# A change to a kernel

A Trainium2 kernel in raw Bass. Each change is traced through the code before it is run; then its result is given, and at the end why.

## The inputs

From the reference program:

~~~python
D_MODEL = 2048
BATCH = 1
SEQ = 512
DEPTH = 1
DEC_BATCH = 8
DEC_SEQ = 16
PAST_LEN = 256
CHUNK = 64
GLA_HEADS = 4
GLA_DK = D_MODEL // 2
GLA_DV = D_MODEL
GLA_DK_HEAD = GLA_DK // GLA_HEADS
GLA_DV_HEAD = GLA_DV // GLA_HEADS
GLA_GATE_RANK = 16
GLA_GATE_NORM = 16.0
CONV_CH = D_MODEL // 2
CONV_WIDTH = 31
PEER_HEADS = 8
PEER_NKEYS = 128
PEER_EXPERTS = PEER_NKEYS * PEER_NKEYS
PEER_DQ = 256
PEER_DQ_HALF = PEER_DQ // 2
PEER_TOPK = 16
PEER_BLOCK = 128
EPS = 1e-6
IN_WIDTHS = (GLA_DK, GLA_DK, GLA_DV, GLA_DV, GLA_GATE_RANK, 2 * CONV_CH, D_MODEL, D_MODEL)
D_IN = GLA_DK * 2 + GLA_DV * 2 + GLA_GATE_RANK + 2 * CONV_CH + 2 * D_MODEL
kernel_name = 'hybrid_gla_conformer_peer_stream_step'
_drawn_inputs = setup_inputs
def setup_inputs(seed: int = 0) -> dict:
    key = jax.random.key(seed)
    ks = jax.random.split(key, 32)
    D = D_MODEL
    L = DEPTH
    def nrm(k, shape, s):
        return jax.random.normal(k, shape, jnp.float32) * s
    return {
        'x_prompt': nrm(ks[0], (BATCH, SEQ, D), 1.0),
        'x_sample': nrm(ks[1], (DEC_BATCH, DEC_SEQ, D), 1.0),
        'state_gla': nrm(ks[2], (L, DEC_BATCH, GLA_HEADS, GLA_DK_HEAD, GLA_DV_HEAD), 0.1),
        'cache_conv': nrm(ks[3], (L, DEC_BATCH, CONV_WIDTH - 1, CONV_CH), 0.5),
        'c_prompt': nrm(ks[4], (BATCH, D), 1.0),
        'c_sample': nrm(ks[5], (DEC_BATCH, D), 1.0),
        'w_ada': nrm(ks[6], (L, D, 6 * D), 0.5 * D ** -0.5),
        'b_ada': nrm(ks[7], (L, 6 * D), 0.02),
        'g_pre_mix': 1.0 + nrm(ks[8], (L, D), 0.02),
        'g_post_mix': 1.0 + nrm(ks[9], (L, D), 0.02),
        'w_in': nrm(ks[10], (L, D, D_IN), D ** -0.5),
        'w_alpha_up': nrm(ks[11], (L, GLA_GATE_RANK, GLA_DK), GLA_GATE_RANK ** -0.5),
        'b_alpha': nrm(ks[12], (L, GLA_DK), 0.1),
        'g_gla_out': 1.0 + nrm(ks[13], (L, GLA_DV_HEAD), 0.02),
        'w_gla_o': nrm(ks[14], (L, GLA_DV, D), GLA_DV ** -0.5),
        'w_dw': nrm(ks[15], (L, CONV_WIDTH, CONV_CH), CONV_WIDTH ** -0.5),
        'b_dw': nrm(ks[16], (L, CONV_CH), 0.02),
        'g_conv_ln': 1.0 + nrm(ks[17], (L, CONV_CH), 0.02),
        'b_conv_ln': nrm(ks[18], (L, CONV_CH), 0.02),
        'w_conv_o': nrm(ks[19], (L, CONV_CH, D), CONV_CH ** -0.5),
        'w_out': nrm(ks[20], (L, D, D), D ** -0.5),
        'g_pre_ffn': 1.0 + nrm(ks[21], (L, D), 0.02),
        'g_post_ffn': 1.0 + nrm(ks[22], (L, D), 0.02),
        'w_pq': nrm(ks[23], (L, D, PEER_HEADS * PEER_DQ), D ** -0.5),
        'k_sub1': nrm(ks[24], (L, PEER_NKEYS, PEER_DQ_HALF), PEER_DQ_HALF ** -0.5),
        'k_sub2': nrm(ks[25], (L, PEER_NKEYS, PEER_DQ_HALF), PEER_DQ_HALF ** -0.5),
        'u_exp': nrm(ks[26], (L, PEER_EXPERTS, D), D ** -0.5),
        'v_exp': nrm(ks[27], (L, PEER_EXPERTS, D), 0.25),
    }
def setup_inputs(seed=0):
    import zlib
    import numpy as np
    out = dict(_drawn_inputs(seed))
    spreads = {}
    factors = {'g_gla_out': 2.719, 'b_conv_ln': 2.904, 'g_post_ffn': 8.0}
    for name, (base, spread) in spreads.items():
        noise = np.random.default_rng([zlib.crc32(name.encode()), seed]).standard_normal(out[name].shape)
        drawn = base * np.exp(spread * noise) if base else spread * noise
        out[name] = __import__('jax').numpy.asarray(drawn.astype(out[name].dtype))
    for name, factor in factors.items():
        out[name] = (out[name] * factor).astype(out[name].dtype)
    return out
~~~

## The kernel

This version passes the check below. Parts that the changes do not touch are left out, as marked.

~~~python
import itertools
from contextlib import ExitStack, contextmanager
import numpy as np
import concourse.bass as bass
from concourse import mybir
F32 = mybir.dt.float32
F32R = mybir.dt.float32r
U32 = mybir.dt.uint32
ALU = mybir.AluOpType
ACT = mybir.ActivationFunctionType
AX = mybir.AxisListType
P = 128
D = 2048
NP_TOK = 512
STREAMS = 8
ST_TOK = 16
NTOK = NP_TOK + STREAMS * ST_TOK
TT = NTOK // P
TP = NP_TOK // P
KD = D // P
NSEQ = 1 + STREAMS
# ... lines 22 to 30 left out
TAPS = 31
HIST = TAPS - 1
PH = 8
NKEY = 128
TOPK = 16
SLOTS = PH * TOPK
EPS = 1e-6
GATE_NORM = 16.0
NCOL = 512
QK = 4
QPC = KD // QK
# ... lines 42 to 47 left out
K_ID, K_CUMP, K_RESTP, K_CUMS, K_RESTS, K_ONES, K_TRI, K_IOTA = (P * n for n in range(8))
K_INDP = 8 * P
K_INDS = K_INDP + 2
# ... lines 51 to 53 left out
DN = ND * P
GT = tuple(range(ND, TT))
UNIT = 1024
# ... lines 57 to 77 left out
        self.eng, self.sem, self.base, self.n = eng, sem, 0, 0
    def mark(self, ins):
        ins.then_inc(self.sem, 1)
        self.n += 1
        return ins
# ... lines 83 to 85 left out
        self.outer, self.before = (self.base, self.n), self.base + self.n
# ... lines 87 to 95 left out
def _build(nc, a, stack):
    stage_sems = []
    def sem(name):
        stage_sems.append(nc.alloc_semaphore(name))
        return stage_sems[-1]
    @contextmanager
    def stage():
        before = len(stage_sems)
# ... lines 104 to 108 left out
    def dram(name, shape, dt=F32):
        return nc.dram_tensor(name, shape, dt).ap()
    def sb(st, name, shape, dt=F32):
        return st.enter_context(nc.sbuf_tensor(name, shape, dt))
    d_mod = dram("d_mod", (NSEQ, 6 * D))
    d_mod2t = dram("d_mod2t", (P, 2 * KD * 10))
    d_qin, d_kin, d_kout = (dram(n, (NTOK, DK)) for n in ("d_qin", "d_kin", "d_kout"))
    d_v, d_r = dram("d_v", (NTOK, DV)), dram("d_r", (NTOK, DV))
    d_gates = dram("d_gates", (NTOK, 2 * D))
    d_u = dram("d_u", (NTOK, CC))
    d_mb, d_m, d_mix = (dram(n, (NTOK, D)) for n in ("d_mb", "d_m", "d_mix"))
    d_x2, d_h2 = (dram(n, (NTOK, D)) for n in ("d_x2", "d_h2"))
    d_decay = dram("d_decay", (P, DK // P, 2 * TP + STREAMS))
    d_w = dram("d_w", (NKEY, P, DN))
# ... lines 123 to 128 stand in the diff
    sb(stack, "act_area", [P, 2 * TT * KD * P])
    half = 4 * TT * KD * P
    act_hi = nc.alloc_sbuf_tensor_at("act_hi", [P, TT, KD, P], F32R, offset=area)
    act_lo = nc.alloc_sbuf_tensor_at("act_lo", [P, TT, KD, P], F32R, offset=area + half)
    main_scope = stack.enter_context(ExitStack())
    w_in_st = sb(main_scope, "w_stage", [P, QPC, QK, NCOL])
    split_at = -(-nc.sbuf_base // 32) * 32
    w_hi = sb(main_scope, "w_hi", [P, 2, QK, NCOL], F32R)
    w_lo = sb(main_scope, "w_lo", [P, 2, QK, NCOL], F32R)
    ps = stack.enter_context(nc.psum_tensor("ps", [P, 8, NCOL], F32))
    ident = kc[:, K_ID:K_ID + P]
# ... lines 140 to 157 left out
    def load_quarter(sp, c, q, src):
        sp.wait_ge(w_split, c * QPC + (q + 1))
        sp.dma_start(w_in_st[:, q], src).then_inc(w_landed[q], 16)
# ... lines 161 to 167 left out
    def split_lo(dve, c, q):
        dve.wait_ge(w_hi_done, c * QPC + (q + 1))
        dve.tensor_tensor(w_lo[:, q % 2], w_in_st[:, q], w_hi[:, q % 2].bitcast(F32),
                          ALU.subtract).then_inc(w_split, 1)
# ... lines 172 to 175 left out
    def multiply_chunk(pe, c, g, quarters=QPC, q0=0, between=None, beside=None, block_ready=None):
        for q in range(quarters):
            pe.wait_ge(w_split, c * QPC + (q0 + q + 1 + QPC))
            for t in range(TT):
                if q == 0:
                    pe.wait_ge(bank_free, g * TT + (t + 1))
                for kk in range(QK):
                    k = q * QK + kk
                    if block_ready is not None and t == 0:
                        pe.wait_ge(block_ready, k + 1)
                    at = (slice(None), t, k)
                    mm = product(pe, ps[:, t], (act_hi[at], act_lo[at]),
                                 (w_hi[:, (q0 + q) % 2, kk], w_lo[:, (q0 + q) % 2, kk]),
                                 k == 0, k == quarters * QK - 1)
# ... lines 190 to 193 left out
                if beside:
                    beside(q, t)
            if between:
# ... lines 197 to 212 stand in the diff
        s_c, s_b, s_csplit, s_modout = sem("s_c"), sem("s_b"), sem("s_csplit"), sem("s_modout")
        s_csig, mod_read = sem("s_csig"), sem("mod_read")
        s_g9, x_in = sem("n1_g9"), [sem(f"n1_x{t}") for t in range(TT)]
# ... lines 216 to 218 left out
        gain_done, mt_ready, mt_taken = sem("n1_gain"), sem("n1_mtready"), sem("n1_mttaken")
        m2_ready, m2_taken, m2_clear = sem("n2_mtready"), sem("n2_mttaken"), sem("n2_mtclear")
        h_prompt, h_sample, h_hi = sem("n1_prompt"), sem("n1_sample"), sem("n1_hi")
        half_hi, half_lo, half_used = sem("ada_hi"), sem("ada_lo"), sem("ada_used")
# ... lines 223 to 249 stand in the diff
                rows_k = x_t[:, TP, k].rearrange("p (j n) -> p j n", j=STREAMS)
                by_stream = [mod_t[:, m, k, 1:NSEQ].unsqueeze(2).broadcast_to([P, STREAMS, ST_TOK]) for m in range(2)]
# ... lines 252 to 265 stand in the diff
            act.wait_ge(s_c, 16)
            act.activation(c_sig[:], c_in[:], ACT.Sigmoid).then_inc(s_csig, 1)
            def extras(c):
# ... lines 269 to 275 left out
                t = c - SCALE0
# ... lines 277 to 279 left out
                t = c - TURN0 - 1
                if 0 <= t < TT:
                    for g in range(4):
                        act.wait_ge(xt_ready, 4 * t + g + 1)
                        act.activation(x_t[:, t, 4 * g:4 * g + 4].rearrange("p k n -> p (k n)"), ps[:, 4 + g],
# ... lines 285 to 293 stand in the diff
                        act.wait_ge(xt_taken, GROUPS)
                    act.activation(x_t[:, 0:TP, k], x_t[:, 0:TP, k], ACT.Identity, scale=mod_t[:, 1, k, 0:1],
                                   bias=mod_t[:, 0, k, 0:1]).then_inc(h_prompt, 1)
# ... lines 297 to 300 left out
            for c in range(NA):
# ... lines 302 to 311 left out
            act.wait_ge(half_used, 2 * QPC * NA - 2)
            act.sem_inc(w_hi_done, NA * QPC)
            split_hi(act, NA, 0, 0)
        @block.vector
# ... lines 316 to 334 stand in the diff
                    dve.wait_ge(x_squared, TT)
                    dve.tensor_scalar(nss[:, 1], nss[:, 0], 1.0 / D, EPS, ALU.mult, ALU.add).then_inc(x_var, 1)
                if c == TT + 1:
                    dve.wait_ge(x_std, 1)
                    dve.reciprocal(nss[:, 3], nss[:, 2]).then_inc(x_rstd, 1)
                if c == MT - 1:
                    dve.wait_ge(s_g9, 16)
                    dve.wait_ge(mod_read, 8)
                    dve.scalar_tensor_tensor(out=mod[:, D:2 * D], in0=mod[:, D:2 * D], scalar=1.0, in1=g9[:],
                                             op0=ALU.add, op1=ALU.mult).then_inc(gain_done, 1)
                if c == MT + 1:
                    dve.wait_ge(mt_ready, 1)
# ... lines 347 to 359 stand in the diff
                if c == NA - 1:
                    dve.wait_ge(m2_ready, 1)
                    dve.wait_ge(h_prompt, KD)
                    dve.wait_ge(h_sample, 2 * KD)
                    dve.tensor_copy(mod_t[:].rearrange("p m k s -> p (m k s)"), ps[:, 3, 0:2 * KD * 10]
# ... lines 365 to 372 stand in the diff
                dve.wait_ge(half_hi, n + 1)
                q = n // 2 % QPC
                dve.tensor_tensor(half_of(w_lo, n), w_in_st[:, q, n % 2 * QH:(n % 2 + 1) * QH],
                                  half_of(w_hi, n).bitcast(F32),
                                  ALU.subtract).then_inc(w_split if n % 2 else half_lo, 1)
            low_half(0)
            low_half(1)
            for c in range(NA):
# ... lines 381 to 383 left out
                if c < NA - 1:
# ... lines 385 to 388 left out
            split_lo(dve, NA, 0)
        @block.tensor
        def _(pe):
            pe.sem_inc(w_used, 1 + NA * (QPC - 1))
            pe.sem_inc(acc_done, 1)
            pe.sem_inc(bank_free, TT)
            pe.wait_ge(s_csplit, 1)
            pe.wait_ge(s_const, 16)
            for c in range(NA):
                for j in range(2 * QPC):
# ... lines 399 to 405 left out
                    for kk in range(QH):
                        k = j * QH + kk
                        mm = product(pe, ps[0:NSEQ + 1, c % 2], (c_hi[:, k], c_lo[:, k]),
                                     (half_of(w_hi, n)[:, kk], half_of(w_lo, n)[:, kk]), k == 0, k == KD - 1)
                    mm.then_inc(half_used, 1)
                if c == NA - 1:
                    pe.wait_ge(half_used, 2 * QPC * NA)
                    pe.sem_inc(acc_done, NA)
                t = c - TURN0
# ... lines 415 to 423 left out
                if c == MT:
                    pe.wait_ge(gain_done, 1)
                    for m in range(2 * KD):
                        mm = pe.transpose(ps[:, 2, 10 * m:10 * m + NSEQ], mod[:, m * P:(m + 1) * P],
# ... lines 428 to 434 stand in the diff
                                          kc[0:NSEQ, K_ID:K_ID + NSEQ])
                    mm.then_inc(m2_ready, 1)
    chunks = NA
    sums = 0
    acc_base = 1 + NA
    t_count = [0]
    def transpose_group(pe, G, g, src):
        pe.wait_ge(t_taken, G + 1)
        for j in range(4):
            mm = pe.transpose(ps[:, 4 + g, j * P:(j + 1) * P], src[:, j * P:(j + 1) * P], ident)
# ... lines 445 to 449 left out
    def take_lo(dve, G, g, t):
        dve.wait_ge(t_hi, G + 1)
        dve.tensor_tensor(act_lo[:, bass.ds(t, 1), 4 * g:4 * g + 4].rearrange("p o j n -> p (o j n)"),
                          ps[:, 4 + g],
                          act_hi[:, bass.ds(t, 1), 4 * g:4 * g + 4].rearrange("p o j n -> p (o j n)").bitcast(F32),
                          ALU.subtract).then_inc(t_taken, 1)
    t_groups = 0
    NHALF = DK // NCOL
    c_q0 = NA
# ... lines 459 to 468 left out
    at = np.cumsum([0, NTOK, HIST + NP_TOK, STREAMS * (HIST + ST_TOK), NP_TOK, NTOK - NP_TOK, TAPS + 1]).tolist()
# ... lines 470 to 476 left out
    with stage() as (st, block):
# ... lines 478 to 531 left out
        def _(pool):
# ... lines 533 to 548 left out
            with pool.Fori(0, NHALF) as i:
# ... lines 550 to 553 left out
                pool.dma_start(d_decay[:, bass.ds(i * QK, QK), :], decay[:]).then_inc(s_decay, 16)
# ... lines 555 to 579 left out
        def _(pe):
# ... lines 581 to 587 left out
            def small(i, n):
# ... lines 589 to 596 left out
                elif n < NM - 1:
                    t, rest = (n - TT) // 2, (n - TT) % 2
                    pe.wait_ge(la_done, i * TT + (t + 1))
                    at = (K_RESTP if rest else K_CUMP) if t < TP else (K_RESTS if rest else K_CUMS)
                    mm = pe.matmul(small_bank(n), kc[:, at:at + P], la[:, t], start=True, stop=True)
                else:
                    for j in range(QK):
                        for t in range(TT):
                            w, at = (2, K_INDP) if t < TP else (STREAMS, K_INDS)
# ... lines 606 to 636 left out
        def _(act):
# ... lines 638 to 645 left out
            def small(i, n):
                act.wait_ge(m_ready, i * NM + (n + 1))
                src = small_bank(n)
# ... lines 649 to 655 left out
                elif n < NM - 1:
                    t, rest = (n - TT) // 2, (n - TT) % 2
                    if rest:
                        act.activation(e_rest[:, t], src, ACT.Exp, scale=1.0 / GATE_NORM).then_inc(m_free, 1)
                    else:
                        act.wait_ge(kout_free, i * TT + TT)
                        lk.mark(act.activation(e_pos[:, t], src, ACT.Exp, scale=1.0 / GATE_NORM))
                        act.activation(e_neg[:, t], src, ACT.Exp, scale=-1.0 / GATE_NORM).then_inc(m_free, 1)
# ... lines 664 to 710 left out
        def _(dve):
# ... lines 712 to 714 left out
            dve.tensor_tensor(lr_lo[:], lr_st, lr_hi[:].bitcast(F32), ALU.subtract).then_inc(s_lrs, 1)
            def small(i, n):
                if n < TT:
                    dve.wait_ge(s_soft, i * TT + (n + 1))
                    dve.scalar_tensor_tensor(out=la[:, n], in0=small_bank(n), scalar=0.0, in1=la[:, n],
                                             op0=ALU.min, op1=ALU.subtract).then_inc(la_done, 1)
# ... lines 721 to 806 left out
    with stage() as (st, block):
# ... lines 808 to 891 left out
        def _(dve):
            lk = link(dve, "dve")
            def lo(k):
                dve.wait_ge(s_yhi, k + 1)
                dve.tensor_tensor(act_lo[:, :, k], y_all[:, k].rearrange("p (t n) -> p t n", t=TT),
                                  act_hi[:, :, k].bitcast(F32), ALU.subtract).then_inc(s_ylo, 1)
            for k in range(CT):
                dve.tensor_tensor(y_all[:, k], y_all[:, k], mean, ALU.subtract).then_inc(s_cent, 1)
# ... lines 900 to 934 left out
    HALVES = 2 * TP + 2 * STREAMS
    with stage() as (st, block):
# ... lines 937 to 970 left out
        def _(sp):
            def load(T):
# ... lines 973 to 978 left out
                for n, src in enumerate((d_qin, d_kin, d_kout)):
                    sp.dma_start(qk[:, T % NS, n], src[rows_t, h * DKH:(h + 1) * DKH]).then_inc(s_in[T % NS], 16)
# ... lines 981 to 984 left out
            sp.dma_start(g_out[:], a["g_gla_out"].broadcast_to([P, DVH])).then_inc(s_gout, 16)
# ... lines 986 to 1149 left out
        def _(dve):
            dve.memset(q_diag_s[:], 0.0).then_inc(s_clear, 1)
            dve.wait_ge(s_dec, 16)
            def mask(T):
# ... lines 1154 to 1156 left out
                if T % TT == TP:
                    dve.tensor_tensor(att[:, T % 2], ps[:, 1, 0:P], kc[:, K_CUMS:K_CUMS + P], ALU.mult).then_inc(at_taken, 1)
# ... lines 1159 to 1196 left out
            def low_turned_o(T):
                h, t = TILES[T]
                at = act_hi[:, t, 4 * h:4 * h + 4].rearrange("p j n -> p (j n)").bitcast(F32)
                dve.wait_ge(ot_hi, T + 1)
                dve.tensor_tensor(act_lo[:, t, 4 * h:4 * h + 4].rearrange("p j n -> p (j n)"), ps[:, 7], at,
                                  ALU.subtract).then_inc(ot_lo, 1)
# ... lines 1203 to 1217 left out
    def project_stage(name, weight, dst, c0, g0, src=None, G0=0, gated=False, credit=False, then=None, loaded=False):
        n_ch = D // NCOL
        with stage() as (st, block):
# ... lines 1221 to 1229 left out
            def _(sp):
                for q in range(0 if loaded else QPC):
                    load_quarter(sp, c0, q, rows(weight, 0, q))
                if src is not None:
                    with sp.Fori(0, TT) as t:
                        for g in range(4):
                            sp.wait_ge(t_taken, t * 4 + (G0 + g + 1))
                            sp.dma_start(xt[:, g], src[bass.ds(t * P, P), g * NCOL:(g + 1) * NCOL]).then_inc(s_x[g], 16)
# ... lines 1238 to 1322 left out
    NH = 2 * PH
    top_at = 229344 - 4 * (2 * TT - 3) * NH * TOPK
    top_all = nc.alloc_sbuf_tensor_at("top_all", [P, TT, NH, TOPK], F32, offset=top_at)
    topi_a = nc.alloc_sbuf_tensor_at("topi_a", [P, 3, NH, TOPK], U32, offset=kc_at + 4 * K_CUMP)
    topi_b = nc.alloc_sbuf_tensor_at("topi_b", [P, TT - 3, NH, TOPK], U32, offset=top_at + 4 * TT * NH * TOPK)
    topi_all = [topi_a[:, t] if t < 3 else topi_b[:, t - 3] for t in range(TT)]
    def mid_stage(c_m, g_m, c_p, g_p, G0):
# ... lines 1330 to 1333 left out
        with stage() as (st, block):
# ... lines 1335 to 1347 left out
            v1_sum, v1_var, v1_std, v1_rstd = (sem("mid_1" + n) for n in ("sum", "var", "std", "rstd"))
# ... lines 1349 to 1365 left out
            def _(sp):
# ... lines 1367 to 1370 left out
                for i in range(n_ch):
# ... lines 1372 to 1375 left out
                    at = slice(2 * D + i * NCOL, 2 * D + (i + 1) * NCOL)
                    sp.dma_start(postc[:, 0], d_mod[0:1, at].broadcast_to([P, NCOL])).then_inc(post_in, 16)
                    for j in range(STREAMS):
                        sp.dma_start(postc[j * ST_TOK:(j + 1) * ST_TOK, 1],
                                     d_mod[1 + j:2 + j, at].broadcast_to([ST_TOK, NCOL])).then_inc(post_in, 16)
# ... lines 1381 to 1400 left out
            def _(pool):
# ... lines 1402 to 1406 left out
                def row_load(n, kind, at):
                    if kind == 0:
                        pool.dma_start(grow, d_mod[0:1, at:at + D].broadcast_to([P, D])).then_inc(rows_in, 16)
                        return n + 16
                    for j in range(STREAMS):
                        pool.dma_start(grow[j * ST_TOK:(j + 1) * ST_TOK],
                                       d_mod[1 + j:2 + j, at:at + D].broadcast_to([ST_TOK, D])).then_inc(rows_in, 16)
# ... lines 1414 to 1591 left out
            def _(dve):
# ... lines 1593 to 1633 left out
                def low(k):
                    dve.wait_ge(h_hi, k + 1)
                    dve.tensor_tensor(act_lo[:, :, k], turned2[:, :, k], act_hi[:, :, k].bitcast(F32),
                                      ALU.subtract).then_inc(h_lo, 1)
# ... lines 1638 to 1658 left out
                def lists(n):
                    i, t = divmod(n, TT)
                    dve.wait_ge(p_copied, n + 1)
                    for r in range(2):
# ... lines 1663 to 1671 left out
                        if r == 0:
                            settle()
                            for j in range(4):
                                lk.mark(dve.match_replace(sc[:, n % 4, j], top_all[:, t, 4 * i + j, eight], sc[:, n % 4, j],
# ... lines 1676 to 1702 left out
    project_stage("yo", a["w_gla_o"], d_m, c_o0, g_o0, gated=True, credit=True, then=a["w_out"], loaded=True)
    mid_stage(c_o0 + n_ch, g_o0 + n_ch, c_o0 + 2 * n_ch, g_o0 + 2 * n_ch, t_groups)
    main_scope.close()
# ... lines 1706 to 1714 stand in the diff
    NH = 2 * PH
    NW = P // 4
    NQ = P // 8
    NC = 88
    RING1, RING2 = 4, 5
    half = 4 * TT * KD * P
    spare = 4 * ND * KD * P
    FIRST_BY = 4 * ("act", "dve", "act", "pool")
    SECOND_BY = 4 * ("dve", "pool", "dve", "dve")
    def makers(table, Q):
        who = table[Q % len(table)]
        return who, sum(table[n % len(table)] == who for n in range(Q + 1))
    at_sb = nc.alloc_sbuf_tensor_at
    one1 = at_sb("one1", [P, RING1, 8, P], F32, offset=area + spare)
    hot = at_sb("hot", [P, PH, TOPK, TOPK], F32, offset=area + half + spare)
    dist = at_sb("dist", [P, 8, P], F32, offset=area + half + spare + 4 * NH * P)
    pij = at_sb("pij", [P, 4, PH, TOPK], U32, offset=area + half + spare + 4 * NH * P + 32 * P)
    pf = at_sb("pf", [P, 4, PH, TOPK], F32, offset=area + half + spare + 4 * NH * P + 48 * P)
    with stage() as (st, block):
        topf = sb(st, "topf", [P, NH, TOPK])
        cand = sb(st, "cand", [P, PH, NC])
        best = sb(st, "best", [P, PH, TOPK])
        pos = sb(st, "pos", [P, PH, TOPK], U32)
        step1 = sb(st, "step1", [P, PH, TOPK])
        row0 = sb(st, "row0", [P, TOPK])
        sel = sb(st, "sel", [P, TT, 2, PH, TOPK])
        idf = sb(st, "idf", [P, PH, TOPK])
        ex_t = sb(st, "ex_t", [P, 2, PH, TOPK])
        den = sb(st, "den", [P, 2, PH])
# ... lines 1744 to 1749 stand in the diff
        s_one2 = {who: sem("r_one2" + who) for who in ("pool", "dve")}
        w_ready, w_taken, w_out = sem("r_wready"), sem("r_wtaken"), [sem(f"r_wout{h}") for h in range(2)]
        def first_hot(eng, who, Q):
            if Q >= RING1:
                eng.wait_ge(w_ready, 2 * (Q - RING1) + 2)
            t, q = divmod(Q, NQ)
            if who == "dve":
                made = eng.tensor_tensor(one1[:, Q % RING1], iota.unsqueeze(1).broadcast_to([P, 8, P]),
                                         id_t[:, t % 2, 0, 8 * q:8 * q + 8].unsqueeze(2).broadcast_to([P, 8, P]),
# ... lines 1759 to 1764 left out
        def second_hot(eng, who, Q):
            if Q >= RING2:
                eng.wait_ge(w_ready, 2 * (Q - RING2) + 2)
            t, q = divmod(Q, NQ)
            for j in range(8):
                n = 8 * q + j
                made = eng.tensor_scalar(one2[:, Q % RING2, j], iota, id_t[:, t % 2, 1, n:n + 1],
                                         id_t[:, t % 2, 2, n:n + 1], ALU.is_equal, ALU.mult)
# ... lines 1773 to 1787 stand in the diff
                    Q = t * NQ + q
                    if makers(SECOND_BY, Q)[0] == "pool":
                        second_hot(pool, "pool", Q)
# ... lines 1791 to 1793 left out
        def _(pe):
            def turn_ids(t):
# ... lines 1796 to 1798 left out
                for n in range(3):
                    src = sel[:, t, n].rearrange("p h k -> p (h k)") if n < 2 else wt_all[:, t * SLOTS:(t + 1) * SLOTS]
                    mm = pe.transpose(ps[:, 5, n * P:(n + 1) * P], src, ident)
                mm.then_inc(id_ready, 1)
            def spread(t, q):
                Q = t * NQ + q
# ... lines 1805 to 1808 left out
                for h in range(2):
                    G = 2 * Q + h
                    if G >= 2:
                        pe.wait_ge(w_taken, G - 1)
                    for j in range(4):
# ... lines 1814 to 1823 stand in the diff
                act.wait_ge(s_ex, t + 1)
                act.activation(ex_t[:, 1], ex_t[:, 0], ACT.Exp).then_inc(s_exd, 1)
            def near(t, q):
                Q = t * NQ + q
# ... lines 1828 to 1849 left out
            for t in range(ND):
# ... lines 1851 to 1853 left out
                for q in range(NQ):
# ... lines 1855 to 1864 left out
        def _(dve):
# ... lines 1866 to 1898 left out
            for t in range(TT):
# ... lines 1900 to 1927 left out
                lk.mark(dve.tensor_tensor(hot[:], pf[:, 3].unsqueeze(3).broadcast_to(wide),
                                          row0[:].unsqueeze(1).unsqueeze(1).broadcast_to(wide), ALU.is_ge))
# ... lines 1930 to 1933 left out
                lk.mark(dve.tensor_tensor(hot[:], hot[:], step1[:].unsqueeze(2).broadcast_to(wide), ALU.mult))
# ... lines 1935 to 1940 left out
                number = kc[:, K_IOTA:K_IOTA + TOPK].unsqueeze(1).unsqueeze(1).broadcast_to(wide)
                lk.mark(dve.tensor_tensor(hot[:], pf[:, 0].unsqueeze(3).broadcast_to(wide), number, ALU.is_equal))
                lk.sync()
                lk.mark(dve.tensor_tensor(hot[:], hot[:], keyf[:, :, 1].unsqueeze(2).broadcast_to(wide), ALU.mult))
# ... lines 1945 to 1948 left out
                if t >= ND:
# ... lines 1950 to 1952 left out
                    lk.mark(dve.tensor_copy(idx_all[:, t * SLOTS:(t + 1) * SLOTS], idf[:].rearrange("p h k -> p (h k)")))
# ... lines 1954 to 1957 left out
                lk.sync()
                lk.mark(dve.tensor_tensor(wt_all[:, t * SLOTS:(t + 1) * SLOTS].rearrange("p (h k) -> p h k", h=PH),
                                          ex_t[:, 1], den[:, 1].unsqueeze(2).broadcast_to([P, PH, TOPK]), ALU.mult))
# ... lines 1961 to 1966 stand in the diff
    spare = 4 * ND * KD * P
    NG = len(GT)
    NS = NG * SLOTS
    LAG = 10
    LAGV = 4
    DEPTH = 4
# ... lines 1973 to 1978 left out
    h_row = at_sb("h_row", [P, D], F32, offset=area + spare)
    acc = at_sb("acc", [P, D], F32, offset=area + spare + 4 * D)
    c_hi = at_sb("cx_hi", [P, DEPTH, DN], F32R, offset=area + half + spare)
    c_lo = at_sb("cx_lo", [P, DEPTH, DN], F32R, offset=area + half + spare + 4 * DEPTH * DN)
    dots, gel, coef = (at_sb(name, [P, NS], F32, offset=area + half + spare + 8 * DEPTH * DN + 4 * NS * n)
                       for n, name in enumerate(("dots", "gel", "coef")))
    f_sum = at_sb("f_sum", [P, ND, D], F32, offset=area)
    f3 = at_sb("f_three", [P, D], F32, offset=area + half)
    post = [at_sb(f"post{g}", [P, D], F32, offset=area + half + 4 * D * (1 + g)) for g in range(2)]
# ... lines 1988 to 1997 left out
    with stage() as (st, block):
# ... lines 1999 to 2025 left out
        def _(sp):
            sp.dma_start(h_row[:], d_h2[GT[0] * P:(GT[0] + 1) * P, :]).then_inc(h_in[0], 16)
            def load_item(i, src):
                if i >= 3:
                    sp.wait_ge(lo_done, i - 2)
                sp.dma_start(stg[:, i % 3], src).then_inc(st_in[i % 3], 16)
# ... lines 2032 to 2034 left out
            def load_coefs(j):
# ... lines 2036 to 2042 left out
                sp.dma_start(gwr[:, j % 4], d_w[j] if j < NKEY else d_gw[j - NKEY]).then_inc(gwr_in[j % 4], 16)
# ... lines 2044 to 2050 left out
            for m in range(NKEY, 2 * NKEY):
                load_v(m)
                load_coefs(m)
                if m == NKEY + 8:
# ... lines 2055 to 2057 left out
                    sp.dma_start(post[0][:], d_post[0:1].broadcast_to([P, D])).then_inc(p_in[0], 16)
                    for j in range(STREAMS):
                        sp.dma_start(post[1][j * ST_TOK:(j + 1) * ST_TOK],
                                     d_post[1 + j:2 + j].broadcast_to([ST_TOK, D])).then_inc(p_in[1], 16)
# ... lines 2062 to 2096 left out
        def _(pe):
# ... lines 2098 to 2101 left out
            def score(n):
                bank = n % 2
                for j in range(2):
# ... lines 2105 to 2108 left out
                    for kk in range(KD // 2):
                        k = j * (KD // 2) + kk
                        at = slice(kk * P, (kk + 1) * P)
# ... lines 2112 to 2114 left out
            def add_up(m):
# ... lines 2116 to 2118 left out
                for t in range(ND):
                    for hb in range(2):
                        if m == NKEY:
                            pe.wait_ge(ev_done, 2 * t + hb + 1)
                        at, cols = slice(t * P, (t + 1) * P), slice(hb * NCOL, (hb + 1) * NCOL)
# ... lines 2124 to 2134 left out
        def _(act):
# ... lines 2136 to 2149 left out
            def coef_high(m):
                if m < NKEY:
                    act.wait_ge(gw_done, m + 1)
                    src = gob[:, m % 3]
                else:
                    act.wait_ge(gwr_in[m % 4], 16 * (m // 4 + 1))
                    src = gwr[:, m % 4]
                if m >= DEPTH:
                    act.wait_ge(pe_used, v_item(m - DEPTH) + 1)
                act.activation(c_hi[:, m % DEPTH], src, ACT.Copy).then_inc(chi_done, 1)
# ... lines 2160 to 2163 left out
            def evict(half_cols):
                for t in range(ND):
                    for hb in range(2):
                        at = half_cols * UNIT + hb * NCOL
                        act.activation(f_sum[:, t, at:at + NCOL], ps[:, 2 + 2 * t + hb], ACT.Copy).then_inc(ev_done, 1)
# ... lines 2169 to 2202 left out
            for t in range(ND):
                for hb in range(2):
                    at = UNIT + hb * NCOL
                    act.activation(f_sum[:, t, at:at + NCOL], ps[:, 2 + 2 * t + hb], ACT.Copy).then_inc(ev_done, 1)
# ... lines 2207 to 2218 left out
        def _(dve):
            def low(i):
                dve.wait_ge(hi_done, i + 1)
                dve.tensor_tensor(w_lo[:, i % DEPTH], stg[:, i % 3], w_hi[:, i % DEPTH].bitcast(F32),
                                  ALU.subtract).then_inc(lo_done, 1)
# ... lines 2224 to 2227 left out
            def coef_low(m):
                dve.wait_ge(chi_done, m + 1)
                src = gob[:, m % 3] if m < NKEY else gwr[:, m % 4]
                dve.tensor_tensor(c_lo[:, m % DEPTH], src, c_hi[:, m % DEPTH].bitcast(F32),
                                  ALU.subtract).then_inc(clo_done, 1)
# ... lines 2233 to 2290 left out
            def mean_of(t, src, counted):
                dve.wait_ge(counted[0], counted[1])
                dve.tensor_scalar(ss[:, t, 1:2], src, 1.0 / D, EPS, ALU.mult, ALU.add).then_inc(s_ms, 1)
# ... lines 2294 to 2322 left out
def layout(inp):
    f = {k: np.asarray(v) for k, v in inp.items()}
    k, spread = constants()
    c = np.concatenate([f["c_prompt"], f["c_sample"]], 0)
# ... lines 2327 to 2333 stand in the diff
        "g_pre_mix": f["g_pre_mix"],
        "w_in": f["w_in"][0],
        "g_gla_out": f["g_gla_out"],
        "g_post_mix": f["g_post_mix"], "g_pre_ffn": f["g_pre_ffn"], "g_post_ffn": f["g_post_ffn"],
        "taps": np.concatenate([f["w_dw"][0].T, f["b_dw"].T], 1),
        "cacheT": np.ascontiguousarray(f["cache_conv"][0].transpose(2, 0, 1)),
        "cache": f["cache_conv"][0],
        "lnp": np.stack([f["g_conv_ln"][0].reshape(CT, P).T, f["b_conv_ln"][0].reshape(CT, P).T], 1),
        "w_conv_o": f["w_conv_o"][0], "w_gla_o": f["w_gla_o"][0], "w_out": f["w_out"][0], "w_pq": f["w_pq"][0],
        "state": f["state_gla"].reshape(STREAMS, DK, DVH),
        "w_alpha": np.concatenate([f["w_alpha_up"][0], f["b_alpha"]], 0),
        "keys": np.stack([f["k_sub1"][0].T, f["k_sub2"][0].T], 1),
        "u_exp": by_key2[0].reshape(NKEY * NKEY, D), "v_exp": by_key2[1].reshape(NKEY * NKEY, D),
        "u_turned": by_key2[0].reshape(NKEY, P, KD, P).transpose(0, 3, 2, 1).reshape(NKEY, P, KD * P),
# ... lines 2348 to 2353 left out
def kernel(**inputs):
    import concourse.bacc as bacc
    from concourse.bass_utils import run_bass_kernel_spmd
    arrays = {name: np.ascontiguousarray(value) for name, value in layout(inputs).items()}
# ... lines 2358 to 2372 left out
~~~

## The check

Each version is built for the chip and then run in the instruction-level simulator with its race detector on. The run must end, and the outputs must be finite and agree with the reference within bounds. A version can fail by a data race, a semaphore race, a deadlock, NaN or inf, wrong values, a read of memory that it has not written, or a refusal by the build. The simulator fills memory that was never written with NaN and refuses most reads of bytes that still belong to an earlier tile. The race detector takes semaphore waits and drains, with what follows from them, as order. Queue order serves between TensorE's matmuls and transposes, except in the row-tile case below; on another engine it does not order a compute instruction's write after an earlier compute instruction's read, whatever the distance. It also counts as data races, when nothing orders them, two engines on one PSUM bank and 32-partition quadrant, reads included; two matmuls from different row tiles of one tiling mode into one bank and quadrant; and two Pool instructions in which different Q7 cores both read or both write the same 16 partitions, the cores being counted from each operand's start partition. A wait on an engine's compute instruction covers its earlier compute instructions. Most reads of SBUF or PSUM bytes last written under another tensor's name are refused, padding included.

## Change 1, to the kernel above

~~~diff
--- before.py
+++ after.py
@@ -123,6 +123,7 @@
     d_gw = dram("d_gw", (NKEY, P, DN))
     d_f3 = dram("d_f3", (P, D))
     d_post = d_mod[:, 5 * D:6 * D]
+    d_c = dram("d_c", (P, KD, NSEQ + 1))
     kc_at = -(-nc.sbuf_base // 32) * 32
     kc = sb(stack, "kc", [P, K_END])
     area = -(-nc.sbuf_base // 32) * 32
@@ -197,16 +198,17 @@
                 between(q)
     def rows(w, col, q):
         return w[q * QK * P:(q + 1) * QK * P, bass.ds(col, NCOL)].rearrange("(k p) n -> p k n", p=P)
-    NA = 6 * D // NCOL
+    NA = 5 * D // NCOL
+    PARTS = (0, 1, 3, 4, 2)
     GROUPS = 4 * TT
     x_rows = nc.alloc_sbuf_tensor_at("n1_rows", [P, TT, D], F32, offset=area)
     x_t = nc.alloc_sbuf_tensor_at("n1_turned", [P, TT, KD, P], F32, offset=area + half)
     with stage() as (st, block):
-        c_in = sb(st, "c_in", [P, KD, NSEQ])
-        c_sig = sb(st, "c_sig", [P, KD, NSEQ])
+        c_in = sb(st, "c_in", [P, KD, NSEQ + 1])
+        c_sig = sb(st, "c_sig", [P, KD, NSEQ + 1])
         c_hi = sb(st, "c_hi", [P, KD, NSEQ + 1], F32R)
         c_lo = sb(st, "c_lo", [P, KD, NSEQ + 1], F32R)
-        mod = sb(st, "mod", [NSEQ, 6 * D])
+        mod = sb(st, "mod", [NSEQ, 5 * D])
         g9 = sb(st, "n1_g9", [NSEQ, D])
         mod_t = sb(st, "mod_t", [P, 2, KD, 10])
         nss = sb(st, "n1_ss", [P, 4, TT])
@@ -223,27 +225,31 @@
         QH = QK // 2
         def half_of(buf, n):
             return buf[:, n // 2 % 2, n % 2 * QH:(n % 2 + 1) * QH]
-        SCALE0, TURN0, MT, AFF0, POST1, SCALE2 = 7, 8, 10, 14, 12, 20
+        SCALE0, TURN0, MT, AFF0, SCALE2 = 7, 8, 10, 14, 16
         def affine_ks(c):
-            return range(2 * (c - AFF0), 2 * (c - AFF0) + 2) if AFF0 <= c < AFF0 + KD // 2 else ()
+            return range(4 * (c - AFF0), 4 * (c - AFF0) + 4) if AFF0 <= c < AFF0 + KD // 4 else ()
+        def place(c):
+            return PARTS[c // 4] * 4 + c % 4
         @block.sync
         def _(sp):
             sp.dma_start(c_in[:], a["cT"]).then_inc(s_c, 16)
             for c in range(NA):
                 for q in range(QPC):
-                    load_quarter(sp, c, q, a["w_ada"][c * QPC + q])
+                    load_quarter(sp, c, q, a["w_ada"][place(c) * QPC + q])
             for q in range(QPC):
                 load_quarter(sp, NA, q, rows(a["w_in"], C_Q, q))
         @block.gpsimd
         def _(pool):
             pool.dma_start(kc[:], a["consts"]).then_inc(s_const, 16)
-            pool.dma_start(mod[:], a["b_ada"].broadcast_to([NSEQ, 6 * D])).then_inc(s_b, 16)
+            pool.dma_start(mod[:], a["b_ada"][:, 0:5 * D].broadcast_to([NSEQ, 5 * D])).then_inc(s_b, 16)
             for t in range(TT):
                 pool.dma_start(x_rows[:, t], a["x"][t * P:(t + 1) * P, :]).then_inc(x_in[t], 16)
             pool.dma_start(g9[:], a["g_pre_mix"].broadcast_to([NSEQ, D])).then_inc(s_g9, 16)
             pool.wait_ge(s_const, 16)
             pool.wait_ge(gain_done, 1)
-            pool.dma_start(g9[:], a["g_post_mix"].broadcast_to([NSEQ, D])).then_inc(s_g9, 16)
+            pool.dma_start(g9[:], a["g_pre_ffn"].broadcast_to([NSEQ, D])).then_inc(s_g9, 16)
+            pool.wait_ge(s_csplit, 1)
+            pool.dma_start(d_c, c_in[:]).then_inc(s_modout, 16)
             pool.wait_ge(mt_taken, 1)
             pool.wait_ge(xt_taken, GROUPS)
             for k in range(KD):
@@ -252,14 +258,13 @@
                 pool.tensor_tensor(rows_k, rows_k, by_stream[1], ALU.mult).then_inc(h_sample, 1)
                 pool.wait_ge(h_sample, 2 * k + 1)
                 pool.tensor_tensor(rows_k, rows_k, by_stream[0], ALU.add).then_inc(h_sample, 1)
-            for n, name in ((1, "g_pre_ffn"), (2, "g_post_ffn")):
-                pool.wait_ge(gain_done, n + 1)
-                pool.dma_start(g9[:], a[name].broadcast_to([NSEQ, D])).then_inc(s_g9, 16)
+            pool.wait_ge(gain_done, 2)
+            pool.dma_start(g9[:], a["g_post_mix"].broadcast_to([NSEQ, D])).then_inc(s_g9, 16)
             pool.wait_ge(m2_taken, 1)
             pool.dma_start(d_mod2t, mod_t[:].rearrange("p m k s -> p (m k s)")).then_inc(s_modout, 16)
-            pool.wait_ge(gain_done, 4)
-            pool.dma_start(d_mod, mod[:]).then_inc(s_modout, 16)
-            pool.wait_ge(s_modout, 32)
+            pool.wait_ge(gain_done, 3)
+            pool.dma_start(d_mod[:, 0:5 * D], mod[:]).then_inc(s_modout, 16)
+            pool.wait_ge(s_modout, 48)
         @block.scalar
         def _(act):
             act.sem_inc(w_split, QPC)
@@ -285,9 +290,9 @@
                                        ACT.Copy).then_inc(xt_taken, 1)
             def affine(c, j):
                 ks = affine_ks(c)
-                if not ks or j % 2 == 0:
+                if not ks:
                     return
-                k = ks[j // 2 % 2]
+                k = ks[j % QPC]
                 if j < QPC:
                     if k == 0:
                         act.wait_ge(mt_taken, 1)
@@ -316,19 +321,16 @@
         def _(dve):
             lk = link(dve, "dve")
             dve.memset(ps[:, 3, 0:2 * KD * 10], 0.0).then_inc(m2_clear, 1)
-            lk.mark(dve.memset(c_hi[:].bitcast(F32), 0.0))
-            lk.mark(dve.memset(c_lo[:].bitcast(F32), 0.0))
             dve.wait_ge(s_csig, 1)
             lk.mark(dve.tensor_tensor(c_in[:], c_in[:], c_sig[:], ALU.mult))
             lk.sync()
-            lk.mark(dve.tensor_copy(c_hi[:, :, 0:NSEQ], c_in[:]))
+            lk.mark(dve.tensor_copy(c_hi[:], c_in[:]))
             lk.sync()
-            dve.tensor_tensor(c_lo[:, :, 0:NSEQ], c_in[:], c_hi[:, :, 0:NSEQ].bitcast(F32),
-                              ALU.subtract).then_inc(s_csplit, 1)
+            dve.tensor_tensor(c_lo[:], c_in[:], c_hi[:].bitcast(F32), ALU.subtract).then_inc(s_csplit, 1)
             dve.wait_ge(s_b, 16)
             def add_chunk(c):
                 dve.wait_ge(half_used, 2 * QPC * (c + 1))
-                m = mod[:, c * NCOL:(c + 1) * NCOL]
+                m = mod[:, place(c) * NCOL:(place(c) + 1) * NCOL]
                 dve.tensor_tensor(m, m, ps[0:NSEQ, c % 2], ALU.add).then_inc(mod_read, 1)
             def extras(c):
                 if c == TT:
@@ -347,13 +349,12 @@
                     dve.tensor_copy(mod_t[:].rearrange("p m k s -> p (m k) s")[:, :, 0:NSEQ],
                                     ps[:, 2, 0:2 * KD * 10].rearrange("p (m s) -> p m s", s=10)[:, :, 0:NSEQ]
                                     ).then_inc(mt_taken, 1)
-                if c == POST1 or c == NA - 1:
-                    n, at = (1, 2 * D) if c == POST1 else (3, 5 * D)
-                    dve.wait_ge(s_g9, 16 * (n + 1))
+                if c == NA - 1:
+                    dve.wait_ge(s_g9, 48)
                     dve.wait_ge(mod_read, c + 1)
-                    dve.tensor_tensor(mod[:, at:at + D], mod[:, at:at + D], g9[:], ALU.mult).then_inc(gain_done, 1)
+                    dve.tensor_tensor(mod[:, 2 * D:3 * D], mod[:, 2 * D:3 * D], g9[:], ALU.mult).then_inc(gain_done, 1)
                 if c == SCALE2:
-                    dve.wait_ge(s_g9, 48)
+                    dve.wait_ge(s_g9, 32)
                     dve.wait_ge(mod_read, c + 1)
                     dve.scalar_tensor_tensor(out=mod[:, 4 * D:5 * D], in0=mod[:, 4 * D:5 * D], scalar=1.0, in1=g9[:],
                                              op0=ALU.add, op1=ALU.mult).then_inc(gain_done, 1)
@@ -365,8 +366,9 @@
                                     ).then_inc(m2_taken, 1)
             def affine_lo(c, n):
                 ks = affine_ks(c - 1)
-                if ks and n % (2 * QPC) in (3, 6):
-                    k = ks[n % (2 * QPC) // 6]
+                at = n % (2 * QPC)
+                if ks and at in (2, 3, 5, 6):
+                    k = ks[(2, 3, 5, 6).index(at)]
                     dve.wait_ge(h_hi, k + 1)
                     dve.tensor_tensor(act_lo[:, :, k], x_t[:, :, k], act_hi[:, :, k].bitcast(F32), ALU.subtract)
             def low_half(n):
@@ -428,7 +430,7 @@
                                           kc[0:NSEQ, K_ID:K_ID + NSEQ])
                     mm.then_inc(mt_ready, 1)
                 if c == SCALE2 + 1:
-                    pe.wait_ge(gain_done, 3)
+                    pe.wait_ge(gain_done, 2)
                     pe.wait_ge(m2_clear, 1)
                     for m in range(2 * KD):
                         mm = pe.transpose(ps[:, 3, 10 * m:10 * m + NSEQ], mod[:, 3 * D + m * P:3 * D + (m + 1) * P],
@@ -1706,9 +1708,9 @@
     idx_all = sb(stack, "idx_all", [P, TT * SLOTS + TOPK], U32)
     wt_all = sb(stack, "wt_all", [P, TT * SLOTS])
     lk = link(None, "dve")
-    route(nc, a, stage, sem, sb, kc, ps, (idx_all, wt_all, top_all, topi_all), area, d_w, lk)
+    route(nc, a, stage, sem, sb, kc, ps, (idx_all, wt_all, top_all, topi_all), area, d_w, lk, d_c, d_post)
     experts(nc, a, stage, sem, sb, ps, (idx_all, wt_all), act_hi, act_lo, area, d_post, d_w, d_gw, d_f3, d_x2, d_h2)
-def route(nc, a, stage, sem, sb, kc, ps, route_sb, area, d_w, lk):
+def route(nc, a, stage, sem, sb, kc, ps, route_sb, area, d_w, lk, d_c, d_post):
     idx_all, wt_all, top_all, topi_all = route_sb
     ident = kc[:, K_ID:K_ID + P]
     iota = kc[:, K_IOTA:K_IOTA + P]
@@ -1744,6 +1746,18 @@
         id_t = sb(st, "id_t", [P, 2, 3, P])
         one2 = sb(st, "one2", [P, RING2, 8, P])
         w_buf = sb(st, "w_buf", [P, 2, NKEY, P // 2])
+        c_all = sb(st, "g2_c", [P, KD, NSEQ + 1])
+        wst = sb(st, "g2_w", [P, 2, QK // 2, NCOL])
+        b_row = sb(st, "g2_b", [1, NCOL])
+        ones = sb(st, "g2_ones", [1, NSEQ + 1])
+        g_rows = wst[0:NSEQ].rearrange("p a k n -> p (a k n)")
+        G2 = 4
+        HALVES = 2 * QPC * G2
+        EARLY = 24
+        g2_ones = sem("g2_onesdone")
+        g2_c, g2_b, g2_in = sem("g2_cin"), sem("g2_bin"), [sem(f"g2_in{n}") for n in range(2)]
+        g2_used, g2_sum, g2_g, g2_done, g2_out = (sem("g2_" + n) for n in ("used", "sum", "gin", "done", "out"))
+        assert nc.sbuf_base <= 229344 - 4 * (2 * TT - 3) * NH * TOPK
         s_ex, s_exd, gate, route_done = sem("r_ex"), sem("r_exd"), sem("r_gate"), sem("r_done")
         id_ready, id_taken, s_dist = (sem("r_" + n) for n in ("idready", "idtaken", "dist"))
         s_one1 = {who: sem("r_one1" + who) for who in ("act", "pool", "dve")}
@@ -1773,15 +1787,33 @@
             made.then_inc(s_one2[who], 1)
         @block.sync
         def _(sp):
+            sp.dma_start(c_all[:], d_c).then_inc(g2_c, 16)
+            for n in range(HALVES):
+                i, h = divmod(n, 2 * QPC)
+                if h == 0:
+                    if i > 0:
+                        sp.wait_ge(g2_sum, i)
+                    at = 5 * D + i * NCOL
+                    sp.dma_start(b_row[:], a["b_ada"][:, at:at + NCOL]).then_inc(g2_b, 16)
+                if n >= 2:
+                    sp.wait_ge(g2_used, n - 1)
+                src = a["w_ada"][(5 * D // NCOL + i) * QPC + h // 2]
+                sp.dma_start(wst[:, n % 2], src[:, h % 2 * (QK // 2):(h % 2 + 1) * (QK // 2), :]).then_inc(g2_in[n % 2], 16)
+            sp.wait_ge(g2_used, HALVES)
+            sp.dma_start(g_rows, a["g_post_ffn"].broadcast_to([NSEQ, D])).then_inc(g2_g, 16)
             for t in range(ND):
                 for h in range(2):
                     sp.wait_ge(w_taken, t * NW + (h + 1) * NW // 2)
                     sp.dma_start(d_w[:, :, t * P + h * P // 2:t * P + (h + 1) * P // 2].rearrange("c p n -> p c n"),
                                  w_buf[:, h]).then_inc(w_out[h], 16)
+            sp.wait_ge(g2_done, G2)
+            sp.dma_start(d_post, g_rows).then_inc(g2_out, 16)
             for h in range(2):
                 sp.wait_ge(w_out[h], 16 * ND)
+            sp.wait_ge(g2_out, 16)
         @block.gpsimd
         def _(pool):
+            pool.memset(ones[:], 1.0).then_inc(g2_ones, 1)
             for t in range(ND):
                 pool.wait_ge(id_taken, t + 1)
                 for q in range(NQ):
@@ -1814,10 +1846,28 @@
                         mm = pe.matmul(ps[:, 6 + G % 2, j * P:(j + 1) * P], one1[:, Q % RING1, 4 * h + j],
                                        one2[:, Q % RING2, 4 * h + j], start=True, stop=True)
                     mm.then_inc(w_ready, 1)
+            def gate_half(n):
+                i, h = divmod(n, 2 * QPC)
+                if n == 0:
+                    pe.wait_ge(g2_c, 16)
+                pe.wait_ge(g2_in[n % 2], 16 * (n // 2 + 1))
+                for kk in range(QK // 2):
+                    k = h * (QK // 2) + kk
+                    mm = pe.matmul(ps[0:NSEQ + 1, i], c_all[:, k], wst[:, n % 2, kk], start=k == 0, stop=False)
+                mm.then_inc(g2_used, 1)
+                if h == 2 * QPC - 1:
+                    pe.wait_ge(g2_b, 16 * (i + 1))
+                    pe.wait_ge(g2_ones, 1)
+                    pe.matmul(ps[0:NSEQ + 1, i], ones[:], b_row[:],
+                              start=False, stop=True).then_inc(g2_sum, 1)
+            for n in range(EARLY):
+                gate_half(n)
             for t in range(ND):
                 turn_ids(t)
                 for q in range(NQ):
                     spread(t, q)
+                    if EARLY + t * NQ + q < HALVES:
+                        gate_half(EARLY + t * NQ + q)
         @block.scalar
         def _(act):
             def weights(t):
@@ -1961,6 +2011,11 @@
                 lk.sync()
                 dve.sem_inc(route_done, 1)
                 extra(NQ)
+            dve.wait_ge(g2_sum, G2)
+            dve.wait_ge(g2_g, 16)
+            for i in range(G2):
+                g = g_rows[:, i * NCOL:(i + 1) * NCOL]
+                dve.tensor_tensor(g, ps[0:NSEQ, i], g, ALU.mult).then_inc(g2_done, 1)
 def experts(nc, a, stage, sem, sb, ps, route_sb, act_hi, act_lo, area, d_post, d_w, d_gw, d_f3, d_x2, d_h2):
     idx_all, wt_all = route_sb
     half = 4 * TT * KD * P
@@ -2327,7 +2382,7 @@
     by_key2 = [f[n][0].reshape(NKEY, NKEY, D).transpose(1, 0, 2) for n in ("u_exp", "v_exp")]
     return {
         "x": np.concatenate([f["x_prompt"].reshape(NP_TOK, D), f["x_sample"].reshape(NTOK - NP_TOK, D)], 0),
-        "cT": np.ascontiguousarray(c.T.reshape(KD, P, NSEQ).transpose(1, 0, 2)),
+        "cT": np.pad(c.T.reshape(KD, P, NSEQ).transpose(1, 0, 2), ((0, 0), (0, 0), (0, 1))),
         "w_ada": f["w_ada"][0].reshape(QPC, QK, P, 6 * D // NCOL, NCOL).transpose(3, 0, 2, 1, 4).reshape(-1, P, QK, NCOL),
         "b_ada": f["b_ada"],
         "consts": k, "spread": spread,
~~~

### Trace

1. The diff in order.
- New DRAM `d_c` (P, 16, 10).
- `NA` goes 24 to 20. `PARTS` and `place` permute chunks. `c_in`/`c_sig` gain a column. `mod` shrinks to 5·D.
- `SCALE2` goes 20 to 16, `POST1` disappears, and `affine_ks` gives 4 per chunk.
- Pool: `g9` loads are reordered, a `d_c` store is added, and `s_modout` ends at 48.
- Act: `affine` works at every `j`.
- Vector: the `c_hi`/`c_lo` memsets are removed; `add_chunk`, the gain steps and `affine_lo` change.
- PE waits `gain_done` 2 rather than 3.
- `route`: new buffers `c_all`, `wst`, `b_row`, `ones`; `g2_*` semaphores; banks 0-3; and `d_post` written there.
- Host: `cT` is padded to 10 columns.

2. The padded column. `cT` is zero in column 9, `c_in` loads all 10, and `c_sig` there is 0.5, so the product is 0. `dve.tensor_copy(c_hi[:], c_in[:])` and the subtract now write all ten columns, so the removed memsets leave nothing unwritten. Each dependent pair keeps an `lk.sync()`. The `ps[:, 3]` memset keeps its own `m2_clear`.

3. Is `d_c` stored too early? The store follows `pool.wait_ge(s_csplit, 1)`. That increment is on the last split, after the product was synchronised. Later accesses of `c_in` are only reads. Pool's final `wait_ge(s_modout, 48)` equals the three DMAs of 16, and there is no intermediate wait that another DMA could meet.

4. Chunk order. `place`: c=0..7 gives 0..7; c=8 gives 12; c=15 gives 19; c=16 gives 8; c=19 gives 11. So the parts finish as 0, 1, 3, 4, 2. `load_quarter` and `add_chunk` both use `place(c)`. At c=16, `mod_read` 17 covers part 4 (c=12..15). At c=17 the transposes read `mod` columns 3D to 5D, all summed, with part 4 scaled by `gain_done` 2. At c=19, `mod_read` 20 covers part 2, which is then multiplied by `g_post_mix`. Steps at c=9 and c=10 use parts 0 and 1, unchanged.

5. `g9` reuse. Load 1 (g_pre_mix) brings `s_g9` to 16, read at c=9 with `gain_done` 1. Load 2 (g_pre_ffn) follows that wait and reaches 32, read at c=16 with `gain_done` 2. Load 3 (g_post_mix) follows `wait_ge(gain_done, 2)` and reaches 48, read at c=19. No two loads are in flight at once, so no wait can be met by a mixed count.
Could Vector at c=19 wait for ever? Load 3 stands behind Pool's `h_sample` loop, which needs `mt_taken` and `xt_taken`, both from chunks up to about 13. PE's `m2_ready` comes at c=17. Pool's later waits, `m2_taken` and `gain_done` 3, come after load 3. No cycle.

6. Affine pacing. c=14 gives k=0..3 and c=17 gives k=12..15, all 16. In `affine`, j=0..3 do the prompt step for `ks[0..3]`; j=4..7 reach the second half with the same four. `h_prompt` stays in k order. The body of the second half is left out. In `affine_lo`, positions 2, 3, 5, 6 map to `ks[0..3]` one chunk later, c=15..18, below NA-1=19. Two halves were split ahead by `low_half(0)` and `low_half(1)`; if the left-out loop continues two ahead, these positions all fall in one `c`.
Does Vector block Act? By the time Vector wants `h_hi` from chunk c-1, it is handling low halves of chunk c, whose high halves Act makes after finishing c-1. Act's affine steps need no later Vector work.
The alias of `act_lo` over `x_t` at k is written only after `h_hi` k+1, the last other read of that column. `mod_t` is overwritten at c=19 only after `h_prompt` 16 and `h_sample` 32.

7. Count constants. `w_used`, `acc_done`, `w_hi_done`, `chunks`, `acc_base` and `c_q0` are written in terms of `NA`, so they move together. 20 is even like 24, so `c % 2` keeps its parity.

8. Space in `route`. New: 640 + 8192 + 2048 + 40 = 10920 bytes. Existing stage buffers: topf 1024, cand 2816, best/pos/step1 1536, row0 64, sel 5120, idf 512, ex_t 1024, den 64, id_t 3072, one2 20480, w_buf 65536, sum 101248. With the new ones this is 112168.
The part before `act_area` is not fully printed, but the first stage of the passing code bounds it. There `act_area` 81920, the w buffers 65536, `mod` 49152, `g9` 8192, the c buffers 2432, `mod_t` 1280 and `nss` 80 make 208592, which leaves at most 20752 below 229344. Route then ends near 20752 + 81920 + 5184 (`idx_all`, `wt_all`) + 112168 = 220024. The assert's limit is 229344 - 7168 = 222176. It holds by about 2 KiB, barring a persistent allocation in left-out lines; alignment costs little.

9. `wst` loads. n=0 and 1 go free. n=2 waits `g2_used` 1 (half 0 done), n=3 waits 2, n=16 waits 15, n=31 waits 30. PE waits `g2_in[n % 2]` at 16·(n//2+1): 16, 16, 32, ..., 256 at n=31. A second DMA on one semaphore starts only after PE consumed the first, so the Trainium skill's warning (DMA page) about two in-flight DMAs sharing a semaphore does not bite.
Data: h=5 takes quarter 2, rows 2:4, k=10, 11; PE uses `k = h * 2 + kk` = 10, 11. Row (20+i)·4+h//2 matches the host's chunk-major layout.

10. `b_row` for i=1 waits `g2_sum` 1, which is the bias matmul that read i=0. That matmul follows half 7, and half 7's load precedes the wait on SP. `ones` is written by Pool's first instruction and PE waits `g2_ones`. `c_all` is waited for at n=0.

11. Matmuls. Stationary [128,10], moving [128,512] fp32, output [10,512] in one bank. `start=k == 0` clears bank i only, per the Trainium skill's PSUM page; interleaved route matmuls printed go to banks 5, 6, 7, so their clears do not touch it. The K=1 bias product starts at partition 0 with `start=False` and accumulates on set bits. It sits at the first row tile, so it is not a second row tile of the same mode.

12. Schedule. PE runs halves 0..23, then `turn_ids(0)`, then 24..31 beside q=0..7 of tile 0. Can SP's late turn to `w_buf` stores deadlock this? SP waits `g2_used` 32, reached at q=7. `spread` there needs `w_taken`, given by the evictor of tile 0; `w_buf` reuse after a store can only matter from tile 1 on. The evictor's own lines are left out. Vector's new waits come after all its tiles, so they hold nothing back.

13. `g_rows` is a view of `wst`, 2·2·512 = 2048 columns on 9 partitions, same tensor name. SP loads it after `g2_used` 32, when every half has been read. Vector waits `g2_sum` 4 and `g2_g` 16, and multiplies in place with one PSUM input. PE has finished banks 0-3 by then; no printed route line uses them. SP waits `g2_done` 4 before storing `d_post`, and waits `g2_out` before the stage ends. Row 9 is never read.

14. Readers of `d_mod` before `route`: the printed post-mix gate read uses 2D to 3D. The other `row_load` offsets are left out; the FFN shift and scale lie in 3D to 5D. `d_post` is read in `experts`, after the store. The result is again gate × `g_post_ffn`, computed in plain fp32.

15. Weighing. No fault is established. The riskiest new access is `g_rows` laid over `wst`, closed by `sp.wait_ge(g2_used, HALVES)` and then `dve.wait_ge(g2_g, 16)`. Remaining doubt lies in the 2 KiB space margin, the left-out affine loop, and any left-out use of banks 0-3. The forecast is a pass.

Verdict before the run: it passes the check (chance of passing: 86 in 100).

### Result

The version passed the check. It also gave the right result on a Trainium2 chip.

## Why change 1 passed

A near version read memory that it had not written, or went out of bounds:

~~~text
RuntimeError: Attempt to read data for sbuf tensor kc (id: 6) accessed memory that's potentially conflicting with
  - topi_a_8603 (line 1328, 
~~~

From that version to this one:

~~~diff
--- before.py
+++ after.py
@@ -1750,8 +1750,10 @@
         wst = sb(st, "g2_w", [P, 2, QK // 2, NCOL])
         b_row = sb(st, "g2_b", [1, NCOL])
+        ones = sb(st, "g2_ones", [1, NSEQ + 1])
         g_rows = wst[0:NSEQ].rearrange("p a k n -> p (a k n)")
         G2 = 4
         HALVES = 2 * QPC * G2
         EARLY = 24
+        g2_ones = sem("g2_onesdone")
         g2_c, g2_b, g2_in = sem("g2_cin"), sem("g2_bin"), [sem(f"g2_in{n}") for n in range(2)]
         g2_used, g2_sum, g2_g, g2_done, g2_out = (sem("g2_" + n) for n in ("used", "sum", "gin", "done", "out"))
@@ -1812,4 +1814,5 @@
         @block.gpsimd
         def _(pool):
+            pool.memset(ones[:], 1.0).then_inc(g2_ones, 1)
             for t in range(ND):
                 pool.wait_ge(id_taken, t + 1)
@@ -1855,5 +1858,6 @@
                 if h == 2 * QPC - 1:
                     pe.wait_ge(g2_b, 16 * (i + 1))
-                    pe.matmul(ps[0:NSEQ + 1, i], kc[0:1, K_ONES:K_ONES + NSEQ + 1], b_row[:],
+                    pe.wait_ge(g2_ones, 1)
+                    pe.matmul(ps[0:NSEQ + 1, i], ones[:], b_row[:],
                               start=False, stop=True).then_inc(g2_sum, 1)
             for n in range(EARLY):
~~~

The most fragile operand is the all-ones stationary row of the bias product in `gate_half`. The passing kernel already keeps ones in `kc` at `K_ONES`, column 5·128 = 640, but `topi_a` is placed at `kc_at + 4 * K_CUMP`. It holds 3·16·16 = 768 words, so it covers `kc` columns 128 to 895. By the `route` stage the ones have given way to index lists.

The near version multiplied `kc[0:1, K_ONES:K_ONES + NSEQ + 1]`, columns 640 to 649, inside that range. Its message names exactly this pair: a read of `kc` in conflict with `topi_a`. The rule comes from the check: most reads of bytes last written under another tensor's name are refused.

This version allocates `ones`, fills it with `pool.memset(ones[:], 1.0).then_inc(g2_ones, 1)`, and has TensorE wait `pe.wait_ge(g2_ones, 1)` before `ones[:]` is read. `ident` (columns 0 to 127) and `iota` (from column 896) lie outside the overlay, so route's other printed uses of `kc` stay valid.

On a chip the near version would likely have multiplied the bias by index bits (not run).

The trace in hindsight. The forecast was right. Step 10 decides the fragile operand: it notes that Pool writes `ones` first and that TensorE waits for `g2_ones`. It never notices that `kc` at `K_ONES` is overlaid by `topi_a`, the reason `ones` exists, so the main risk is closed without being named. Steps 4, 5, 9 and 13 recount correctly, as does step 8: 220024 against 222176, a margin of 2152 bytes. Steps 6, 7, 11, 12 and 14 lean in part on left-out lines (the affine body, offsets built on `NA`, other users of banks 0 to 3, the evictor, `row_load` offsets). The pass settles those doubts and the space doubt for this version.

To carry over. When a change adds work to a late stage and reads a constant table there, compare the columns read with every `alloc_sbuf_tensor_at` placed over that table earlier; if they overlap and those bytes were last written under the other tensor's name, one cure is to give the operand its own written buffer and a wait.
